# A change to a kernel

A Trainium2 kernel in Tile for eight cores. Each change is traced through the code before it is run; then its result is given, and at the end why.

## The inputs

From the reference program:

~~~python
D_MODEL = 1024
BATCH = 1
SEQ = 512
DEPTH = 1
D_RNN = 1024
RNN_BLOCKS = 4
RNN_BW = D_RNN // RNN_BLOCKS
CONV_W = 4
LRU_C = 8.0
ATT_GROUPS = ((128, 1), (512, 4), (2048, 16))
N_GROUPS = len(ATT_GROUPS)
ATT_HEADS = 8
ATT_HEAD_DIM = 64
ATT_W = ATT_HEADS * ATT_HEAD_DIM
ATT_BLOCK = 128
OFF_XR = 0
OFF_YR = OFF_XR + D_RNN
OFF_Q = OFF_YR + D_RNN
OFF_K = OFF_Q + N_GROUPS * ATT_W
OFF_V = OFF_K + N_GROUPS * ATT_W
OFF_GA = OFF_V + N_GROUPS * ATT_W
OFF_GB = OFF_GA + D_MODEL
N_IN = OFF_GB + D_MODEL
N_EXPERTS = 32
TOP_K = 4
D_FF = D_MODEL
SWIGLU_ALPHA = 1.702
SWIGLU_LIMIT = 7.0
MOE_BLOCK = 128
PLE_DIM = 256
ALPHA = (2.0 * DEPTH) ** 0.25
BETA = (8.0 * DEPTH) ** -0.25
LN_EPS = 1e-5
kernel_name = 'hybrid_rglru_dilated_attn_moe_deepnorm'
_first_inputs = setup_float32
_narrow_inputs = setup_float32
~~~

The reference program's inputs, by name, type and shape, before any split over the cores:

~~~text
x: bfloat16 [1, 512, 1024]
p: bfloat16 [1, 1, 512, 256]
w_in: bfloat16 [1, 1024, 8704]
conv_w: bfloat16 [1, 4, 1024]
conv_b: bfloat16 [1, 1024]
w_rg: bfloat16 [1, 4, 256, 256]
b_rg: bfloat16 [1, 1024]
w_ig: bfloat16 [1, 4, 256, 256]
b_ig: bfloat16 [1, 1024]
lru_lambda: bfloat16 [1, 1024]
w_rnn_out: bfloat16 [1, 1024, 1024]
w_att_out: bfloat16 [1, 512, 1024]
w_out: bfloat16 [1, 1024, 1024]
ln1_g: bfloat16 [1, 1024]
ln1_b: bfloat16 [1, 1024]
w_router: bfloat16 [1, 1024, 32]
b_router: bfloat16 [1, 32]
w_gate: bfloat16 [1, 32, 1024, 1024]
b_gate: bfloat16 [1, 32, 1024]
w_up: bfloat16 [1, 32, 1024, 1024]
b_up: bfloat16 [1, 32, 1024]
w_down: bfloat16 [1, 32, 1024, 1024]
b_down: bfloat16 [1, 32, 1024]
ln2_g: bfloat16 [1, 1024]
ln2_b: bfloat16 [1, 1024]
w_ple: bfloat16 [1, 256, 1024]
w_ple_gate: bfloat16 [1, 1024, 1024]
b_ple_gate: bfloat16 [1, 1024]
ln3_g: bfloat16 [1, 1024]
ln3_b: bfloat16 [1, 1024]
~~~

## The kernel

This version passes the check below.

~~~python
from contextlib import ExitStack
import numpy as np
import ml_dtypes
import concourse.bass as bass
from concourse import mybir
BF = mybir.dt.bfloat16
I32 = mybir.dt.int32
F32 = mybir.dt.float32
ACT = mybir.ActivationFunctionType
ALU = mybir.AluOpType
AX = mybir.AxisListType
ALPHA = 2.0 ** 0.25
EPS = 1e-5
GROUPS = [list(range(8))]
NEG = -1.0e30
OFF_YR, OFF_Q, OFF_K, OFF_V, OFF_GA, OFF_GB = 1024, 2048, 3584, 5120, 6656, 7680
WBUFS = 16
INFLIGHT = 4
NWARM = 10
CAP = 48
ALL = ("core_a", "core_b", "hbm")
def input_shard_spec():
    return {
        "p": (None, None, ALL, None),
        "conv_w": (None, None, ("core_a", "core_b")),
        "conv_b": (None, ("core_a", "core_b")),
        "w_rg": (None, ("core_a", "core_b"), None, "hbm"),
        "w_ig": (None, ("core_a", "core_b"), None, "hbm"),
        "b_rg": (None, ALL),
        "b_ig": (None, ALL),
        "lru_lambda": (None, ALL),
        "w_gate": (None, ALL, None, None),
        "w_up": (None, ALL, None, None),
        "w_down": (None, ALL, None, None),
        "b_gate": (None, ALL, None),
        "b_up": (None, ALL, None),
    }
def _constants():
    i = np.arange(128)
    cols = {}
    cols["ident"] = np.eye(128)
    cols["tri"] = (i[:, None] < i[None, :]).astype(np.float32)
    cols["ones"] = np.ones((128, 128))
    cols["iota"] = np.tile(i[None, :], (128, 1))
    sel = np.zeros((128, 4, 64))
    for b in range(4):
        for a in range(16):
            sel[a::16, b, b * 16 + a] = 1.0
    cols["sel"] = sel.reshape(128, 256)
    cols["pair"] = 0.5 * (i[:, None] % 64 == i[None, :] % 64)
    causal = i[:, None] >= i[None, :]
    cols["m2"] = np.where(causal & ((i[:, None] - i[None, :]) % 4 == 0), 0.0, NEG)
    return cols
def kernel(tc, ins, outs):
    nc = tc.nc
    pid = nc.partition_id()
    cols = _constants()
    offs, pos = {}, 0
    for k_, v_ in cols.items():
        offs[k_] = (pos, v_.shape[1])
        pos += v_.shape[1]
    table = nc.inline_tensor(np.concatenate(list(cols.values()), 1).astype(ml_dtypes.bfloat16))
    with ExitStack() as es:
        cp = es.enter_context(tc.tile_pool(name="cp", bufs=1))
        wp = es.enter_context(tc.tile_pool(name="wp", bufs=WBUFS))
        ex = es.enter_context(tc.tile_pool(name="ex", bufs=1))
        mix = tc.tile_pool(name="mix", bufs=1)
        mx = mix.__enter__()
        ps = tc.tile_pool(name="ps", bufs=4, space=bass.MemoryType.PSUM)
        pp = ps.__enter__()
        def c(name):
            o, n = offs[name]
            return consts[:, o:o + n]
        def f2k(name):
            return mx.tile([128, 512], F32, name=name, tag="f2k", bufs=6)
        def mmt():
            return pp.tile([128, 512], F32, name="mm")
        def tpt():
            return pp.tile([128, 1024], BF, name="tp", tag="mm")
        consts = cp.tile([128, pos], BF, name="consts")
        ident = consts[:, 0:128]
        xs = [mx.tile([128, 1024], BF, name=f"xs{r}", tag="f2k", bufs=6) for r in range(4)]
        x_v = ins["x"][0].rearrange("(i r) d -> i r d", r=4)
        w_in = ins["w_in"][0]
        def load_cols(dst, off, n, eng):
            eng.dma_start(out=dst, in_=w_in[:, bass.ds(off, n)].rearrange("(k p) c -> p k c", p=128))
        vrow = ex.tile([128, 128], BF, name="vrow")
        warm = mx.tile([128, 512], BF, name="warm", tag="f2k", bufs=6)
        nc.vector.memset(warm[:], 0.0)
        vrow2 = mx.tile([128, 128], BF, name="vrow2")
        nc.vector.memset(vrow2[:], 0.0)
        nc.vector.memset(vrow[:], 0.0)
        nc.scalar.dma_start(out=ident, in_=table[:, 0:128])
        for r in range(4):
            nc.sync.dma_start(out=xs[r][:], in_=x_v[:, r, :])
        nc.scalar.copy(warm[0:1, 0:1], warm[0:1, 1:2])
        nc.scalar.dma_start(out=vrow2[0:8, :], in_=ins["conv_w"][0].rearrange("k (h p) -> (k h) p", p=128))
        nc.scalar.dma_start(out=vrow2[8:10, :], in_=ins["conv_b"][:, :].rearrange("o (h p) -> (o h) p", p=128))
        nc.gpsimd.dma_start(out=vrow2[10:11, :], in_=ins["b_rg"][:, :])
        nc.gpsimd.dma_start(out=vrow2[11:12, :], in_=ins["b_ig"][:, :])
        nc.gpsimd.dma_start(out=vrow2[12:13, :], in_=ins["lru_lambda"][:, :])
        wxr = mx.tile([128, 8, 256], BF, name="wxr")
        wq01 = mx.tile([128, 8, 128], BF, name="wq01", tag="wz", bufs=3)
        wk01 = mx.tile([128, 8, 128], BF, name="wk01", tag="wz", bufs=3)
        wyr = mx.tile([128, 8, 128], BF, name="wyr", tag="wz", bufs=3)
        wqk2 = mx.tile([128, 8, 128], BF, name="wqk2")
        wv = mx.tile([128, 8, 192], BF, name="wv")
        wga = mx.tile([128, 8, 128], BF, name="wga")
        wgb = mx.tile([128, 8, 128], BF, name="wgb")
        wrg = mx.tile([128, 2, 128], BF, name="wrg")
        wig = mx.tile([128, 2, 128], BF, name="wig")
        load_cols(wxr, (pid // 2) * 256, 256, nc.sync)
        for g in range(2):
            load_cols(wq01[:, :, g * 64:(g + 1) * 64], OFF_Q + g * 512 + pid * 64, 64, nc.sync)
        for g in range(2):
            load_cols(wk01[:, :, g * 64:(g + 1) * 64], OFF_K + g * 512 + pid * 64, 64, nc.sync)
        load_cols(wqk2[:, :, 0:64], OFF_Q + 2 * 512 + pid * 64, 64, nc.sync)
        load_cols(wqk2[:, :, 64:128], OFF_K + 2 * 512 + pid * 64, 64, nc.sync)
        nc.sync.dma_start(out=consts[:, 128:], in_=table[:, 128:])
        nc.gpsimd.dma_start(out=wrg[:], in_=ins["w_rg"][0, 0].rearrange("(k p) c -> p k c", p=128))
        nc.gpsimd.dma_start(out=wig[:], in_=ins["w_ig"][0, 0].rearrange("(k p) c -> p k c", p=128))
        for g in range(3):
            load_cols(wv[:, :, g * 64:(g + 1) * 64], OFF_V + g * 512 + pid * 64, 64, nc.sync)
        load_cols(wga, OFF_GA + pid * 128, 128, nc.sync)
        load_cols(wyr, OFF_YR + pid * 128, 128, nc.sync)
        load_cols(wgb, OFF_GB + pid * 128, 128, nc.sync)
        nc.gpsimd.dma_start(out=vrow[0:32, :], in_=ins["b_gate"][0].rearrange("e (j p) -> (e j) p", p=128))
        nc.gpsimd.dma_start(out=vrow[32:64, :], in_=ins["b_up"][0].rearrange("e (j p) -> (e j) p", p=128))
        flight = []
        def piece(dst, src):
            d = nc.sync.dma_start(out=dst, in_=src)
            if len(flight) >= INFLIGHT:
                tc.add_manual_dep(d.ins, flight[-INFLIGHT].ins.name,
                                  mybir.DependencyInfo(mybir.DependencyClass.Sync, mybir.DependencyReason.DATA),
                                  reason="bulk loads in flight")
            flight.append(d)
        def half(src, q):
            w = wp.tile([128, 8, 512], BF, name="w")
            v = src[:, q * 512:(q + 1) * 512].rearrange("(k p) n -> p k n", p=128)
            for k in range(0, 8, 2):
                piece(w[:, k:k + 2, :], v[:, k:k + 2, :])
            return w
        def big(src):
            return [half(src, q) for q in range(2)]
        def cols_of(w, k, j):
            return w[j // 4][:, k, (j % 4) * 128:(j % 4 + 1) * 128]
        w_rnn = big(ins["w_rnn_out"][0])
        w_att = wp.tile([128, 4, 1024], BF, name="w")
        for b in range(4):
            piece(w_att[:, b, :], ins["w_att_out"][0].rearrange("(r b a) n -> b r a n", r=8, b=4)[b])
        w_out = big(ins["w_out"][0])
        xr = mx.tile([128, 2, 515], BF, name="xr")
        k0 = mx.tile([128, 512], BF, name="k0")
        k1 = mx.tile([128, 512], BF, name="k1")
        nc.vector.memset(xr[:, :, 0:3], 0.0)
        nc.vector.memset(k0[64:128, :], 0.0)
        nc.vector.memset(k1[0:64, :], 0.0)
        m0 = mx.tile([128, 4, 512], BF, name="m0")
        m1 = mx.tile([128, 128], BF, name="m1")
        nc.gpsimd.memset(m0[:], 0.0)
        nc.gpsimd.memset(m1[:], 0.0)
        fill = nc.gpsimd.to_reg(NEG)
        for r in range(4):
            mv_ = m0[:, r, :].rearrange("p (r j) -> p r j", r=4)
            nc.gpsimd.affine_select(mv_, mv_, [[-1, 4], [-4, 128]], ALU.is_ge, fill, base=r, channel_multiplier=4)
            nc.gpsimd.affine_select(mv_, mv_, [[1, 4], [4, 128]], ALU.is_ge, fill, base=128 - r, channel_multiplier=-4)
        nc.gpsimd.affine_select(m1[:], m1[:], [[-1, 128]], ALU.is_ge, fill, base=0, channel_multiplier=1)
        def own_tokens(dst, src, eng):
            for q in range(2):
                eng.dma_start(out=dst[q * 64:(q + 1) * 64, :], in_=src[:, q * 512:(q + 1) * 512])
        x_own = mx.tile([128, 512], BF, name="x_own")
        own_tokens(x_own, ins["x"][0, bass.ds(pid * 64, 64), :], nc.gpsimd)
        def vec_rows(pool, nm):
            tl = pool.tile([128, 512], BF, name=nm)
            own_tokens(tl, ins[nm][:, :].to_broadcast([64, 1024]), nc.gpsimd)
            return tl
        ln1 = (vec_rows(mx, "ln1_g"), vec_rows(mx, "ln1_b"))
        wr = ex.tile([128, 8, 32], BF, name="wr")
        nc.gpsimd.dma_start(out=wr[:], in_=ins["w_router"][0].rearrange("(k p) e -> p k e", p=128))
        br = ex.tile([1, 32], BF, name="br")
        nc.gpsimd.dma_start(out=br[:], in_=ins["b_router"][:, :])
        mhalf = ex.tile([128, 1], F32, name="mhalf")
        nc.vector.memset(mhalf[:], -0.5)
        quarter = mx.tile([128, 1], F32, name="quarter")
        nc.vector.memset(quarter[:], 0.25)
        ew = [[], [], [], []]
        def load_gate_up(e):
            g_, u_ = ins["w_gate"][0, e], ins["w_up"][0, e]
            g0, u0 = half(g_, 0), half(u_, 0)
            ew[e] += [[g0, half(g_, 1)], [u0, half(u_, 1)]]
        load_gate_up(0)
        load_gate_up(1)
        ew[0].append(big(ins["w_down"][0, 0]))
        vec = mx.tile([128, 13], F32, name="vec")
        sm = mx.tile([128, 8], F32, name="sm")
        diag = mx.tile([128, 8, 128], BF, name="diag")
        xT = mx.tile([128, 8, 512], BF, name="xT")
        xc = mx.tile([128, 2, 512], BF, name="xc")
        qA = mx.tile([128, 512], BF, name="qA")
        qC = mx.tile([64, 512], BF, name="qC")
        k2 = mx.tile([64, 512], BF, name="k2")
        vv = mx.tile([128, 4, 192], BF, name="vv")
        sg = mx.tile([128, 2, 512], BF, name="sg")
        hp = mx.tile([128, 512], BF, name="hp")
        oT = mx.tile([64, 512], BF, name="oT")
        oT_v = oT[:].rearrange("p (i r) -> p r i", r=4)
        def dil(tl, r):
            return tl.rearrange("p (i r) -> p r i", r=4)[:, r, :]
        def zmm(out, wt):
            for k in range(8):
                nc.tensor.matmul(out, lhsT=wt[:, k, :], rhs=xT[:, k, :], start=(k == 0), stop=(k == 7))
        front = tc.manual_schedule(engines={mybir.EngineType.PE, mybir.EngineType.Pool})
        front.__enter__()
        pw = mmt()
        for i in range(NWARM):
            nc.tensor.matmul(pw[:], lhsT=warm[:, 0:128], rhs=warm[:], start=True, stop=True)
        for r in range(4):
            tp = tpt()
            for k in range(8):
                nc.tensor.transpose(tp[:, k * 128:(k + 1) * 128], xs[r][:, k * 128:(k + 1) * 128], ident)
            for h, cp_ in ((0, nc.vector.tensor_copy), (1, nc.scalar.copy)):
                cp_(xT[:, h * 4:(h + 1) * 4, :].rearrange("p k (i r) -> p k r i", r=4)[:, :, r, :],
                    tp[:, h * 512:(h + 1) * 512].rearrange("p (k i) -> p k i", k=4))
        for h in range(2):
            pz = mmt()
            zmm(pz[:], wxr[:, :, h * 128:(h + 1) * 128])
            nc.scalar.copy(xr[:, h, 3:515], pz[:])
        pz = mmt()
        zmm(pz[:], wq01)
        nc.vector.tensor_copy(qA[:], pz[:])
        tp = tpt()
        nc.tensor.transpose(tp[:, 0:128], vrow2[:], ident)
        nc.vector.tensor_copy(vec[:], tp[:, 0:13])
        for q in range(8):
            nc.vector.tensor_scalar(diag[:, q, :], ident, vec[:, q:q + 1], None, ALU.mult)
        pz = mmt()
        zmm(pz[:], wk01)
        nc.vector.tensor_copy(k0[0:64, :], pz[0:64, :])
        nc.vector.tensor_copy(k1[64:128, :], pz[64:128, :])
        for h in range(2):
            pz = mmt()
            for k in range(4):
                nc.tensor.matmul(pz[:], lhsT=diag[:, 2 * k + h, :], rhs=xr[:, h, k:k + 512], start=(k == 0), stop=(k == 3))
            nc.scalar.activation(xc[:, h, :], pz[:], ACT.Identity, bias=vec[:, 8 + h:9 + h])
        lam = vec[:, 12:13]
        nc.scalar.activation(sm[:, 0:1], lam, ACT.Abs)
        nc.scalar.activation(sm[:, 1:2], sm[:, 0:1], ACT.Exp, scale=-1.0)
        nc.scalar.activation(sm[:, 2:3], sm[:, 1:2], ACT.Ln, bias=1.0)
        nc.vector.tensor_scalar(sm[:, 3:4], lam, -1.0, 0.0, ALU.mult, ALU.max)
        nc.vector.tensor_add(sm[:, 4:5], sm[:, 2:3], sm[:, 3:4])
        nc.vector.tensor_scalar(sm[:, 5:6], sm[:, 4:5], -4.0, None, ALU.mult)
        nc.vector.tensor_scalar(sm[:, 6:8], vec[:, 10:12], 0.5, None, ALU.mult)
        pz = mmt()
        zmm(pz[:], wqk2)
        nc.vector.tensor_copy(qC[:], pz[0:64, :])
        nc.vector.tensor_copy(k2[:], pz[64:128, :])
        sc = {}
        def scores(r):
            s = sc[r] = pp.tile([128, 1024], F32, name="s", bufs=2)
            nc.tensor.matmul(s[:, 0:512], lhsT=ident, rhs=m0[:, r, :], start=True, stop=False)
            nc.tensor.matmul(s[:, 0:512], lhsT=dil(qA[:], r), rhs=k0[:].rearrange("p (j r) -> p r j", r=4), start=False, stop=True)
            nc.tensor.matmul(s[:, 512:640], lhsT=ident, rhs=m1[:], start=True, stop=False)
            nc.tensor.matmul(s[:, 512:640], lhsT=dil(qA[:], r), rhs=dil(k1[:], r), start=False, stop=True)
            nc.tensor.matmul(s[:, 640:768], lhsT=ident, rhs=c("m2"), start=True, stop=False)
            nc.tensor.matmul(s[:, 640:768], lhsT=dil(qC[:], r), rhs=dil(k2[:], r), start=False, stop=True)
            st = mx.tile([128, 4], F32, name="st", bufs=2)
            nc.vector.tensor_reduce(st[:, 0:1], s[:, 0:768], AX.X, ALU.max)
            nc.vector.tensor_scalar(st[:, 1:2], st[:, 0:1], -0.125, None, ALU.mult)
            pe = mx.tile([128, 768], BF, name="pe", tag="wz", bufs=3)
            nc.scalar.activation(pe[:], s[:, 0:768], ACT.Exp, bias=st[:, 1:2], scale=0.125, accum_out=st[:, 2:3])
            nc.vector.reciprocal(st[:, 3:4], st[:, 2:3])
            nc.vector.tensor_scalar(pe[:], pe[:], st[:, 3:4], None, ALU.mult)
            sc[r] = pe
        def probs_T(r):
            tp = tpt()
            for j in range(6):
                nc.tensor.transpose(tp[:, j * 128:(j + 1) * 128], sc[r][:, j * 128:(j + 1) * 128], ident)
            pt = mx.tile([128, 768], BF, name="pt", tag="wz", bufs=3)
            nc.scalar.copy(pt[:], tp[:, 0:768])
            sc[r] = pt
        def attend(r):
            po = mmt()
            for j in range(6):
                lv = vv[:, j, 0:64] if j < 4 else vv[:, r, (j - 3) * 64:(j - 2) * 64]
                nc.tensor.matmul(po[0:64, 0:128], lhsT=lv, rhs=sc[r][:, j * 128:(j + 1) * 128], start=(j == 0), stop=(j == 5))
            nc.vector.tensor_copy(oT_v[:, r, :], po[0:64, 0:128])
        def merge_gate(i, w):
            pz = mmt()
            zmm(pz[:], w)
            nc.scalar.activation(sg[:, i, :], pz[:], ACT.Tanh, scale=0.5)
            nc.vector.tensor_scalar(sg[:, i, :], sg[:, i, :], 0.5, 0.5, ALU.mult, ALU.add)
        def heat(t, n):
            for i in range(n):
                nc.tensor.matmul(t[:, 0:512], lhsT=ident, rhs=consts[:, 0:512], start=True, stop=True)
        scores(0)
        th = []
        for i, w in enumerate((wrg, wig)):
            pz = mmt()
            for h in range(2):
                nc.tensor.matmul(pz[:], lhsT=w[:, h, :], rhs=xc[:, h, :], start=(h == 0), stop=(h == 1))
            t_ = f2k(f"th{i}")
            nc.scalar.activation(t_[:], pz[:], ACT.Tanh, bias=sm[:, 6 + i:7 + i], scale=0.5)
            th.append(t_)
        a_t, bx = th
        nc.scalar.activation(a_t[:], a_t[:], ACT.Exp, bias=sm[:, 5:6], scale=sm[:, 5:6])
        a2 = f2k("a2")
        nc.vector.tensor_mul(a2[:], a_t[:], a_t[:])
        nc.scalar.activation(a2[:], a2[:], ACT.Sqrt, bias=quarter[:], scale=-0.25)
        scores(1)
        for h in range(2):
            pz = mmt()
            for r2 in range(2):
                for k in range(8):
                    nc.tensor.matmul(pz[:, r2 * 192:(r2 + 1) * 192], lhsT=dil(xT[:, k, :], 2 * h + r2), rhs=wv[:, k, :],
                                     start=(k == 0), stop=(k == 7))
            nc.scalar.copy(vv[:, 2 * h:2 * h + 2, :].rearrange("p r d -> p (r d)"), pz[:, 0:384])
        nc.vector.scalar_tensor_tensor(bx[:], bx[:], 1.0, xc[:, bass.ds(pid % 2, 1), :].rearrange("p o t -> p (o t)"),
                                       ALU.add, ALU.mult)
        probs_T(0)
        merge_gate(0, wga)
        scores(2)
        attend(0)
        probs_T(1)
        nc.vector.tensor_mul(bx[:], bx[:], a2[:])
        hh = f2k("hh")
        nc.vector.tensor_tensor_scan(hh[:], a_t[:], bx[:], 0.0, ALU.mult, ALU.add)
        pz = mmt()
        zmm(pz[:], wyr)
        yr = f2k("yr")
        y2 = f2k("y2")
        G0 = 0.7978845608028654
        nc.scalar.copy(yr[:], pz[:])
        nc.scalar.activation(y2[:], pz[:], ACT.Square)
        scores(3)
        attend(1)
        probs_T(2)
        nc.vector.tensor_scalar(y2[:], y2[:], 0.044715 * G0, G0, ALU.mult, ALU.add)
        nc.vector.tensor_mul(y2[:], y2[:], yr[:])
        nc.scalar.activation(y2[:], y2[:], ACT.Tanh)
        nc.vector.scalar_tensor_tensor(y2[:], y2[:], 1.0, yr[:], ALU.add, ALU.mult)
        nc.vector.scalar_tensor_tensor(hp[:], y2[:], 0.5, hh[:], ALU.mult, ALU.mult)
        merge_gate(1, wgb)
        attend(2)
        probs_T(3)
        ht = pp.tile([128, 1024], F32, name="s", bufs=2)
        heat(ht, 3)
        attend(3)
        g_all = mx.tile([128, 2, 8, 64], BF, name="g_all")
        h_all = mx.tile([128, 8, 64], BF, name="h_all")
        o_all = mx.tile([128, 4, 64], BF, name="o_all")
        with tc.collective(replica_groups=GROUPS, shared_outs=[g_all[:], h_all[:], o_all[:]], sems=4) as cc:
            a2a = "R p (S t) -> S p R t"
            i2 = cc.remote_dma_broadcast_einops(h_all[:], hp[:], remote_sem=cc.sems[2], rearrange=a2a)
            i0 = cc.remote_dma_broadcast_einops(g_all[:, 0], sg[:, 0, :], remote_sem=cc.sems[0], rearrange=a2a)
            i1 = cc.remote_dma_broadcast_einops(g_all[:, 1], sg[:, 1, :], remote_sem=cc.sems[1], rearrange=a2a)
            i3 = cc.remote_dma_broadcast_einops(o_all[:], oT[:], remote_sem=cc.sems[3],
                                                rearrange="R (b a) (S t) -> S (R a) b t", sizes={"a": 16})
            cc.wait_inc(cc.sems[0], i0, acquire=[g_all[:, 0]])
            cc.wait_inc(cc.sems[1], i1, acquire=[g_all[:, 1]])
            cc.wait_inc(cc.sems[2], i2, acquire=[h_all[:]])
            cc.wait_inc(cc.sems[3], i3, acquire=[o_all[:]])
        ya = mmt()
        for j in range(8):
            for k in range(8):
                nc.tensor.matmul(ya[:, j * 64:(j + 1) * 64], lhsT=cols_of(w_rnn, k, j), rhs=h_all[:, k, :],
                                 start=(k == 0), stop=(k == 7))
        t1 = f2k("t1")
        t2 = f2k("t2")
        nc.vector.tensor_mul(t1[:], ya[:], g_all[:, 0].rearrange("p r t -> p (r t)"))
        heat(ht, 10)
        yb = mmt()
        for j in range(8):
            for k in range(4):
                nc.tensor.matmul(yb[:, j * 64:(j + 1) * 64], lhsT=w_att[:, k, j * 128:(j + 1) * 128], rhs=o_all[:, k, :],
                                 start=(k == 0), stop=(k == 3))
        heat(ht, 5)
        mg = mx.tile([128, 8, 64], BF, name="mg")
        for h in range(2):
            hs = slice(h * 256, (h + 1) * 256)
            nc.vector.tensor_mul(t2[:, hs], yb[:, hs], g_all[:, 1].rearrange("p r t -> p (r t)")[:, hs])
            nc.vector.tensor_add(mg[:].rearrange("p r t -> p (r t)")[:, hs], t1[:, hs], t2[:, hs])
        pair = ex.tile([128, 128], F32, name="pair")
        nc.vector.tensor_copy(pair[:], c("pair"))
        def by_halves(out, lhs_of, w, n=8, first=True):
            for k in range(n):
                for q in range(2):
                    nc.tensor.matmul(out[q * 64:(q + 1) * 64, :], lhsT=lhs_of(k), rhs=w(k, q),
                                     start=(first and k == 0), stop=(k == n - 1))
        def layer_norm(pool, pq, res, gb, outs_):
            bs = ex.tile([128, 6], F32, name="bs", bufs=2)
            nc.vector.bn_stats(bs[:], res[:])
            mv = ex.tile([128, 8], F32, name="mv", bufs=2)
            nc.vector.bn_aggr(mv[:, 0:2], bs[:])
            nc.vector.tensor_scalar(mv[:, 1:2], mv[:, 1:2], EPS, None, ALU.add)
            nc.tensor.matmul(pq[:, 0:2], lhsT=pair[:], rhs=mv[:, 0:2], start=True, stop=True)
            nc.vector.tensor_copy(mv[:, 2:4], pq[:, 0:2])
            nc.vector.tensor_sub(mv[:, 4:5], mv[:, 0:1], mv[:, 2:3])
            nc.vector.scalar_tensor_tensor(mv[:, 5:6], mv[:, 4:5], mv[:, 4:5], mv[:, 3:4], ALU.mult, ALU.add)
            nc.gpsimd.tensor_tensor(mv[:, 6:7], mv[:, 5:6], mhalf[:], ALU.pow)
            nc.vector.scalar_tensor_tensor(res[:], res[:], mv[:, 2:3], gb[0][:], ALU.subtract, ALU.mult)
            for o in outs_:
                nc.vector.scalar_tensor_tensor(o[:], res[:], mv[:, 6:7], gb[1][:], ALU.mult, ALU.add)
        r1 = ex.tile([128, 512], F32, name="res", bufs=2)
        ph = mmt()
        by_halves(ph, lambda k: mg[:, k, :], lambda k, q: w_out[q][:, k, :])
        nc.vector.scalar_tensor_tensor(r1[:], x_own[:], ALPHA, ph[:], ALU.mult, ALU.add)
        x1 = ex.tile([128, 512], F32, name="x1")
        x1h = ex.tile([128, 512], BF, name="x1h")
        layer_norm(pp, mmt(), r1, ln1, [x1h, x1])
        ps.__exit__(None, None, None)
        mix.__exit__(None, None, None)
        mo = es.enter_context(tc.tile_pool(name="mo", bufs=1, reuse_waits="tile"))
        ps2 = tc.tile_pool(name="ps2", bufs=4, space=bass.MemoryType.PSUM, reuse_waits="tile")
        pp = ps2.__enter__()
        banks = [pp.tile([128, 512], F32, name=f"mm{i}", tag=f"mm{i}", bufs=1) for i in range(4)]
        turn = [0]
        def mm2():
            turn[0] += 1
            return banks[turn[0] % 4]
        def tp2():
            return pp.tile([128, 1024], BF, name="tp", bufs=2)
        for z in banks:
            nc.scalar.mul(z[:], consts[:, 0:512], 0.0)
        x_all = mo.tile([128, 8, 512], BF, name="x_all", tag="land")
        x1l = mo.tile([128, 512], BF, name="x1l")
        nc.vector.tensor_sub(x1l[:], x1[:], x1h[:])
        G = mo.tile([64, 32], BF, name="G")
        G_all = mo.tile([128, 4, 32], BF, name="G_all")
        ccx = tc.collective(replica_groups=GROUPS, shared_outs=[x_all[:], G_all[:]], sems=2)
        cc = ccx.__enter__()
        ix = cc.remote_dma_broadcast_einops(x_all[:], x1h[:], remote_sem=cc.sems[0],
                                            repeat="R (c a) f -> S (R a) c f", sizes={"a": 16})
        xhT = mo.tile([128, 2, 512], BF, name="xhT")
        for i, xx in enumerate((x1h, x1l)):
            tp = tp2()
            for j in range(4):
                nc.tensor.transpose(tp[:, j * 128:(j + 1) * 128], xx[:, j * 128:(j + 1) * 128], ident)
            (nc.vector.tensor_copy if i else nc.scalar.copy)(xhT[:, i, :], tp[:, 0:512])
        pl = mm2()
        nc.tensor.matmul(pl[0:64, 0:32], lhsT=c("ones")[0:1, 0:64], rhs=br[:], start=True, stop=False)
        for i in range(2):
            for j in range(4):
                for q in range(2):
                    nc.tensor.matmul(pl[0:64, 0:32], lhsT=xhT[:, i, j * 128 + q * 64:j * 128 + (q + 1) * 64],
                                     rhs=wr[:, q * 4 + j, :], start=False, stop=(i == 1 and j == 3 and q == 1))
        lg = mo.tile([64, 32], F32, name="lg")
        nc.vector.tensor_copy(lg[:], pl[0:64, 0:32])
        top = mo.tile([64, 8], F32, name="top")
        nc.vector.max(top[:], lg[:])
        msk = mo.tile([64, 32], F32, name="msk")
        nc.vector.tensor_scalar(msk[:], lg[:], top[:, 3:4], None, ALU.is_ge)
        rs = mo.tile([64, 4], F32, name="rs")
        nc.vector.tensor_scalar(rs[:, 0:1], top[:, 0:1], -1.0, None, ALU.mult)
        nc.scalar.activation(lg[:], lg[:], ACT.Exp, bias=rs[:, 0:1])
        nc.vector.tensor_mul(lg[:], lg[:], msk[:])
        nc.vector.tensor_reduce(rs[:, 1:2], lg[:], AX.X, ALU.add)
        nc.vector.reciprocal(rs[:, 2:3], rs[:, 1:2])
        g_made = nc.vector.tensor_scalar(G[:], lg[:], rs[:, 2:3], None, ALU.mult)
        ig = cc.remote_dma_broadcast_einops(G_all[:], G[:], remote_sem=cc.sems[1],
                                            repeat="R (b a) f -> S (R a) b f", sizes={"a": 16})
        at = len(flight)
        load_gate_up(2)
        tc.add_manual_dep(flight[at].ins, g_made.ins.name,
                          mybir.DependencyInfo(mybir.DependencyClass.Sync, mybir.DependencyReason.DATA),
                          reason="gates first")
        ew[1].append(big(ins["w_down"][0, 1]))
        load_gate_up(3)
        ew[2].append(big(ins["w_down"][0, 2]))
        ew[3].append(big(ins["w_down"][0, 3]))
        wple = wp.tile([128, 2, 1024], BF, name="w")
        piece(wple[:], ins["w_ple"][0].rearrange("(k p) n -> p k n", p=128))
        wpg = big(ins["w_ple_gate"][0])
        ln2 = (vec_rows(mo, "ln2_g"), vec_rows(mo, "ln2_b"))
        ln3 = (vec_rows(mo, "ln3_g"), vec_rows(mo, "ln3_b"))
        bd = mo.tile([32, 1024], BF, name="bd")
        nc.gpsimd.dma_start(out=bd[:], in_=ins["b_down"][0])
        bpg = mo.tile([1, 1024], BF, name="bpg")
        nc.gpsimd.dma_start(out=bpg[:], in_=ins["b_ple_gate"][:, :])
        p_own = mo.tile([64, 256], BF, name="p_own")
        nc.gpsimd.dma_start(out=p_own[:], in_=ins["p"][0, 0])
        cc.wait_inc(cc.sems[0], ix, acquire=[x_all[:]])
        cc.wait_inc(cc.sems[1], ig, acquire=[G_all[:]])
        ccx.__exit__(None, None, None)
        GT = mo.tile([32, 64], BF, name="GT")
        tp = tp2()
        nc.tensor.transpose(tp[0:32, 0:64], G[:], ident[0:64, 0:64])
        nc.vector.tensor_copy(GT[:], tp[0:32, 0:64])
        ht = pp.tile([128, 512], F32, name="py", bufs=2)
        heat(ht, 9)
        Gl = mo.tile([128, 4, 4], F32, name="Gl")
        nc.vector.tensor_copy(Gl[:], G_all[:, :, bass.ds(pid * 4, 4)])
        mk = mo.tile([128, 4, 4], BF, name="mk")
        nc.vector.tensor_scalar(mk[:], Gl[:], 0.0, None, ALU.is_gt)
        pc = mm2()
        for b in range(4):
            for b2 in range(b):
                nc.tensor.matmul(pc[:, b * 4:(b + 1) * 4], lhsT=c("ones"), rhs=mk[:, b2, :], start=(b2 == 0), stop=False)
            nc.tensor.matmul(pc[:, b * 4:(b + 1) * 4], lhsT=c("tri"), rhs=mk[:, b, :], start=(b == 0), stop=True)
        for b in range(4):
            nc.tensor.matmul(pc[:, 16:20], lhsT=c("ones"), rhs=mk[:, b, :], start=(b == 0), stop=(b == 3))
        tg = mo.tile([128, 4, 4], F32, name="tg")
        nc.vector.scalar_tensor_tensor(tg[:].rearrange("p b e -> p (b e)"), pc[:, 0:16], 1.0,
                                       mk[:].rearrange("p b e -> p (b e)"), ALU.add, ALU.mult)
        nc.vector.tensor_scalar(tg[:], tg[:], -1.0, None, ALU.add)
        cnt = mo.tile([1, 4], I32, name="cnt")
        nc.vector.tensor_scalar(cnt[:], pc[0:1, 16:20], 1.0, float(CAP), ALU.max, ALU.min)
        full = mo.tile([1, 6], I32, name="full")
        nc.vector.tensor_copy(full[:, 0:4], pc[0:1, 16:20])
        nc.vector.tensor_reduce(full[:, 4:5], pc[0:1, 16:20], AX.X, ALU.max)
        iota = c("iota")
        tgo = mo.tile([128, 4], F32, name="tgo")
        Gh = mo.tile([128, 4, 4], F32, name="Gh")
        nc.vector.tensor_scalar(Gh[:], Gl[:], 0.5, None, ALU.mult)
        def dyn_mm(e, out, lhsT, rhs, start, stop, wide=0):
            srs, move = width[e]
            m = nc.tensor.matmul(out.shape_from_register(srs[0]), lhsT=lhsT, rhs=rhs.shape_from_register(srs[wide]),
                                 start=start, stop=stop)
            tc.add_manual_dep(m.ins, move.ins.name,
                              mybir.DependencyInfo(mybir.DependencyClass.NoSync, mybir.DependencyReason.SCHED_ONLY),
                              reason="shape register")
        def static_mm(e, out, lhsT, rhs, start, stop):
            nc.tensor.matmul(out, lhsT=lhsT, rhs=rhs, start=start, stop=stop)
        def slots(e):
            s0 = mo.tile([128, 4, 128], BF, name="Sel", bufs=2)
            s1 = mo.tile([128, 4, 128], BF, name="SelG", bufs=2)
            if CAP < 128:
                nc.vector.memset(s0[:], 0.0)
                nc.vector.memset(s1[:], 0.0)
            for b in range(4):
                nc.vector.tensor_scalar(s0[:, b, 0:CAP], iota[:, 0:CAP], tg[:, b, e:e + 1], None, ALU.is_equal)
            for b in range(4):
                nc.vector.tensor_scalar(s1[:, b, 0:CAP], iota[:, 0:CAP], tg[:, b, e:e + 1], Gh[:, b, e:e + 1], ALU.is_equal, ALU.mult)
            return s0, s1
        def gather(e, s0, mm_):
            xg = mo.tile([128, 8, 128], BF, name="xg", bufs=2)
            for q in range(2):
                pg = mm2()
                for k4 in range(4):
                    for b in range(4):
                        mm_(e, pg[:, k4 * 128:(k4 + 1) * 128], x_all[:, q * 4 + b, k4 * 128:(k4 + 1) * 128], s0[:, b, :],
                            b == 0, b == 3)
                (nc.vector.tensor_copy if q else nc.scalar.copy)(xg[:, q * 4:(q + 1) * 4, :].rearrange("p k s -> p (k s)"), pg[:])
            return xg
        def swiglu(pg, pu, hT, q):
            gb = mo.tile([128, 512], BF, name="gb", bufs=2)
            ub = mo.tile([128, 512], BF, name="ub", bufs=2)
            tt = mo.tile([128, 512], BF, name="tt", bufs=2)
            nc.vector.tensor_scalar(gb[:], pg[:], 7.0, None, ALU.min)
            nc.scalar.activation(tt[:], gb[:], ACT.Tanh, scale=0.851)
            nc.vector.tensor_scalar(ub[:], pu[:], -7.0, 7.0, ALU.max, ALU.min)
            nc.vector.scalar_tensor_tensor(tt[:], tt[:], 1.0, gb[:], ALU.add, ALU.mult)
            nc.vector.scalar_tensor_tensor(hT[:, q * 4:(q + 1) * 4, :].rearrange("p j s -> p (j s)"), ub[:], 1.0, tt[:],
                                           ALU.add, ALU.mult)
        def gate_up(e, xg):
            hT = mo.tile([128, 8, 128], BF, name="hT", bufs=2)
            for q in range(2):
                pg, pu = mm2(), mm2()
                for (pt_, w, vo) in ((pg, ew[e][0][q], 0), (pu, ew[e][1][q], 32)):
                    for j4 in range(4):
                        j = q * 4 + j4
                        js = slice(j4 * 128, (j4 + 1) * 128)
                        for k in range(8):
                            dyn_mm(e, pt_[:, js], w[:, k, js], xg[:, k, :], k == 0, False)
                        r = vo + e * 8 + j
                        dyn_mm(e, pt_[:, js], vrow[:], ident[:, r:r + 1].to_broadcast([128, 128]), False, True, wide=1)
                swiglu(pg, pu, hT, q)
            return hT
        def down(e, hT):
            ys = mo.tile([128, 1024], BF, name="ys", bufs=3)
            for q in range(2):
                down_half(ew[e][2], hT, ys, q)
            return ys
        def down_half(wd, hT, ys, q):
            py = pp.tile([128, 512], F32, name="py", bufs=2)
            for j in range(8):
                nc.tensor.matmul(py[:], lhsT=hT[:, j, :], rhs=wd[q][:, j, :], start=(j == 0), stop=(j == 7))
            (nc.vector.tensor_copy if q else nc.scalar.copy)(ys[:, q * 512:(q + 1) * 512], py[:])
        def gates_T(s1):
            g = mo.tile([128, 4, 128], BF, name="GTe", bufs=4)
            tp = tp2()
            for b in range(4):
                nc.tensor.transpose(tp[:, b * 128:(b + 1) * 128], s1[:, b, :], ident)
            nc.vector.tensor_copy(g[:].rearrange("p b t -> p (b t)"), tp[:, 0:512])
            return g
        part = mo.tile([128, 4, 1024], BF, name="part")
        s0, s1 = slots(0)
        xg = gather(0, s0, static_mm)
        width = []
        for e in range(4):
            n = nc.tensor.value_load(cnt[0:1, e:e + 1], min_val=1, max_val=CAP)
            srs = [nc.tensor.shape_register(2 * e + i) for i in range(2)]
            width.append((srs, nc.tensor.move_shape(srs, [[(1, n)], [(0, n)]])))
        fullest = nc.values_load(full[0:1, 4:5], min_val=0, max_val=512)
        ys, GTe, hT = [], [], []
        def overflow(e, blk):
            f_hT, f_ys, f_gt = hT[2], ys[1], GTe[0]
            wg, wu, wd = ew[3][0], ew[3][1], ew[2][2]
            nc.vector.tensor_scalar(tgo[:], tg[:, :, e], float(-CAP * blk), None, ALU.add)
            for b in range(4):
                nc.vector.tensor_scalar(s0[:, b, 0:CAP], iota[:, 0:CAP], tgo[:, b:b + 1], None, ALU.is_equal)
                nc.vector.tensor_scalar(s1[:, b, 0:CAP], iota[:, 0:CAP], tgo[:, b:b + 1], Gh[:, b, e:e + 1], ALU.is_equal, ALU.mult)
            for q in range(2):
                pg = mm2()
                for k4 in range(4):
                    for b in range(4):
                        nc.tensor.matmul(pg[:, k4 * 128:(k4 + 1) * 128], lhsT=x_all[:, q * 4 + b, k4 * 128:(k4 + 1) * 128],
                                         rhs=s0[:, b, :], start=(b == 0), stop=(b == 3))
                nc.scalar.copy(xg[:, q * 4:(q + 1) * 4, :].rearrange("p k s -> p (k s)"), pg[:])
            for q in range(2):
                pg, pu = mm2(), mm2()
                for pt_, w, vo in ((pg, wg[q], 0), (pu, wu[q], 32)):
                    for j4 in range(4):
                        js = slice(j4 * 128, (j4 + 1) * 128)
                        r = vo + e * 8 + q * 4 + j4
                        for k in range(8):
                            nc.tensor.matmul(pt_[:, js], lhsT=w[:, k, js], rhs=xg[:, k, :], start=(k == 0), stop=False)
                        nc.tensor.matmul(pt_[:, js], lhsT=vrow[:], rhs=ident[:, r:r + 1].to_broadcast([128, 128]),
                                         start=False, stop=True)
                swiglu(pg, pu, f_hT, q)
            for b in range(4):
                tp = tp2()
                nc.tensor.transpose(tp[:, 0:128], s1[:, b, :], ident)
                nc.vector.tensor_copy(f_gt[:, b, :], tp[:, 0:128])
            for q in range(2):
                down_half(wd, f_hT, f_ys, q)
                for b in range(4):
                    po = mm2()
                    nc.tensor.matmul(po[:], lhsT=f_gt[:, b, :], rhs=f_ys[:, q * 512:(q + 1) * 512], start=True, stop=True)
                    sl = slice(q * 512, (q + 1) * 512)
                    nc.vector.tensor_add(part[:, b, sl], po[:], part[:, b, sl])
        def overflow_all():
            counts = [nc.values_load(full[0:1, e:e + 1], min_val=0, max_val=512) for e in range(4)]
            for e in range(4):
                with tc.If(counts[e] > CAP):
                    for w, src in ((ew[3][0], "w_gate"), (ew[3][1], "w_up"), (ew[2][2], "w_down")):
                        for q in range(2):
                            v = ins[src][0, e][:, q * 512:(q + 1) * 512].rearrange("(k p) n -> p k n", p=128)
                            nc.sync.dma_start(out=w[q][:], in_=v)
                    overflow(e, 1)
                    for blk in range(2, -(-512 // CAP)):
                        with tc.If(counts[e] > CAP * blk):
                            overflow(e, blk)
        def combine_first():
            for q in range(2):
                for b in range(4):
                    po = mm2()
                    for i in range(3):
                        nc.tensor.matmul(po[:], lhsT=GTe[i][:, b, :], rhs=ys[i][:, q * 512:(q + 1) * 512],
                                         start=(i == 0), stop=(i == 2))
                    (nc.vector.tensor_copy if b % 2 else nc.scalar.copy)(part[:, b, q * 512:(q + 1) * 512], po[:])
        for e in range(4):
            hT.append(gate_up(e, xg))
            GTe.append(gates_T(s1))
            if e < 3:
                s0, s1 = slots(e + 1)
                xg = gather(e + 1, s0, dyn_mm)
            if e > 0:
                ys.append(down(e - 1, hT[e - 1]))
        pT = mo.tile([128, 2, 64], BF, name="pT")
        tp = tp2()
        for k in range(2):
            nc.tensor.transpose(tp[:, k * 64:(k + 1) * 64], p_own[:, k * 128:(k + 1) * 128], ident[0:64, 0:64])
        nc.vector.tensor_copy(pT[:].rearrange("p k t -> p (k t)"), tp[:, 0:128])
        y3 = mo.tile([128, 1024], BF, name="ys", bufs=3)
        down_half(ew[3][2], hT[3], y3, 0)
        combine_first()
        with tc.If(fullest > CAP):
            overflow_all()
        p_all = mo.tile([128, 4, 1024], BF, name="p_all", tag="land")
        with tc.collective(replica_groups=GROUPS, shared_outs=[p_all[:]], sems=2) as cc:
            incs = []
            for q in range(2):
                sl = slice(q * 512, (q + 1) * 512)
                if q:
                    down_half(ew[3][2], hT[3], y3, 1)
                for b in range(4):
                    po = mm2()
                    nc.tensor.matmul(po[:], lhsT=GTe[3][:, b, :], rhs=y3[:, sl], start=True, stop=(b % 2 == 1))
                    if b % 2:
                        nc.vector.tensor_add(part[:, b, sl], po[:], part[:, b, sl])
                    else:
                        nc.tensor.matmul(po[:], lhsT=ident, rhs=part[:, b, sl], start=False, stop=True)
                        nc.scalar.copy(part[:, b, sl], po[:])
                incs.append(cc.remote_dma_broadcast_einops(p_all[:, :, sl], part[:, :, sl], remote_sem=cc.sems[q],
                                                           rearrange="R (S a) b f -> S (R a) b f"))
            for q in range(2):
                cc.wait_inc(cc.sems[q], incs[q], acquire=[p_all[:, :, q * 512:(q + 1) * 512]])
        ple = mo.tile([128, 512], F32, name="ple")
        pq = mm2()
        by_halves(pq, lambda k: pT[:, k, :], lambda k, q: wple[:, k, q * 512:(q + 1) * 512], n=2)
        nc.vector.tensor_scalar(ple[:], pq[:], 0.5, None, ALU.mult)
        r2 = ex.tile([128, 512], F32, name="res", bufs=2)
        ph = mm2()
        for q in range(2):
            nc.tensor.matmul(ph[q * 64:(q + 1) * 64, :], lhsT=GT[:], rhs=bd[:, q * 512:(q + 1) * 512], start=True, stop=False)
        for q in range(2):
            for b in range(4):
                nc.tensor.matmul(ph[q * 64:(q + 1) * 64, :], lhsT=c("sel")[:, b * 64:(b + 1) * 64],
                                 rhs=p_all[:, b, q * 512:(q + 1) * 512], start=False, stop=(b == 3))
        nc.vector.scalar_tensor_tensor(r2[:], x1[:], ALPHA, ph[:], ALU.mult, ALU.add)
        x2 = mo.tile([128, 512], F32, name="x2")
        x2h = mo.tile([128, 512], BF, name="x2h")
        layer_norm(pp, mm2(), r2, ln2, [x2h, x2])
        x2T = mo.tile([128, 4, 128], BF, name="x2T")
        tp = tp2()
        for j in range(4):
            nc.tensor.transpose(tp[:, j * 128:(j + 1) * 128], x2h[:, j * 128:(j + 1) * 128], ident)
        nc.vector.tensor_copy(x2T[:].rearrange("p k t -> p (k t)"), tp[:, 0:512])
        r3 = ex.tile([128, 512], F32, name="res", bufs=2)
        ph = mm2()
        for q in range(2):
            nc.tensor.matmul(ph[q * 64:(q + 1) * 64, :], lhsT=c("ones")[0:1, 0:64], rhs=bpg[:, q * 512:(q + 1) * 512],
                             start=True, stop=False)
        by_halves(ph, lambda k: x2T[:, k % 4, (k // 4) * 64:(k // 4 + 1) * 64], lambda k, q: wpg[q][:, k, :], first=False)
        tt = mo.tile([128, 512], F32, name="tg3")
        nc.scalar.activation(tt[:], ph[:], ACT.Tanh, scale=0.5)
        nc.vector.scalar_tensor_tensor(tt[:], tt[:], 1.0, ple[:], ALU.add, ALU.mult)
        nc.vector.scalar_tensor_tensor(r3[:], x2[:], ALPHA, tt[:], ALU.mult, ALU.add)
        xo = mo.tile([128, 512], BF, name="xo")
        layer_norm(pp, mm2(), r3, ln3, [xo])
        every = mo.tile([128, 8, 512], BF, name="every", tag="land")
        with tc.collective(replica_groups=GROUPS, shared_outs=[every[:]], sems=1) as cc:
            inc = cc.remote_dma_broadcast_einops(every[:], xo[:], remote_sem=cc.sems[0],
                                                 repeat="R (c a) f -> S (R a) c f", sizes={"a": 16})
            cc.wait_inc(cc.sems[0], inc, acquire=[every[:]])
        o_v = outs[0][0].rearrange("(r b a) d -> b r a d", r=8, b=4)
        for b in range(4):
            for q in range(2):
                (nc.sync if b % 2 else nc.scalar).dma_start(out=o_v[b][:, :, q * 512:(q + 1) * 512], in_=every[:, q * 4 + b, :])
        front.__exit__(None, None, None)
        ps2.__exit__(None, None, None)
~~~

## The check

Each version is built for the chip and then run in the instruction-level simulator with its race detector on. The run must end, and the outputs must be finite and agree with the reference within bounds. A version can fail by a data race, a semaphore race, a deadlock, NaN or inf, wrong values, a read of memory that it has not written, or a refusal by the build. The simulator fills memory that was never written with NaN and refuses most reads of bytes that still belong to an earlier tile. Tile gives a tile its slot at its first write; tiles of one tag take their slots in the order in which the code first writes them, while other ready work may be reordered; a deadlock over slots is found when the kernel is built. The race detector takes semaphore waits and drains, with what follows from them, as order. Queue order serves between TensorE's matmuls and transposes, except in the row-tile case below; on another engine it does not order a compute instruction's write after an earlier compute instruction's read, whatever the distance. It also counts as data races, when nothing orders them, two engines on one PSUM bank and 32-partition quadrant, reads included; two matmuls from different row tiles of one tiling mode into one bank and quadrant; and two Pool instructions in which different Q7 cores both read or both write the same 16 partitions, the cores being counted from each operand's start partition. A wait on an engine's compute instruction covers its earlier compute instructions. Most reads of SBUF or PSUM bytes last written under another tensor's name are refused, padding included.

## Change 1, to the kernel above

~~~diff
--- before.py
+++ after.py
@@ -506,7 +506,6 @@
         nc.vector.tensor_scalar(cnt[:], pc[0:1, 16:20], 1.0, float(CAP), ALU.max, ALU.min)
         full = mo.tile([1, 6], I32, name="full")
         nc.vector.tensor_copy(full[:, 0:4], pc[0:1, 16:20])
-        nc.vector.tensor_reduce(full[:, 4:5], pc[0:1, 16:20], AX.X, ALU.max)
         iota = c("iota")
         tgo = mo.tile([128, 4], F32, name="tgo")
         Gh = mo.tile([128, 4, 4], F32, name="Gh")
@@ -566,7 +565,7 @@
                 swiglu(pg, pu, hT, q)
             return hT
         def down(e, hT):
-            ys = mo.tile([128, 1024], BF, name="ys", bufs=3)
+            ys = mo.tile([128, 1024], BF, name="ys", bufs=4)
             for q in range(2):
                 down_half(ew[e][2], hT, ys, q)
             return ys
@@ -590,10 +589,16 @@
             n = nc.tensor.value_load(cnt[0:1, e:e + 1], min_val=1, max_val=CAP)
             srs = [nc.tensor.shape_register(2 * e + i) for i in range(2)]
             width.append((srs, nc.tensor.move_shape(srs, [[(1, n)], [(0, n)]])))
+        mka = mo.tile([128, 4, 32], BF, name="mka")
+        nc.vector.tensor_scalar(mka[:], G_all[:], 0.0, None, ALU.is_gt)
+        pa = mm2()
+        for b in range(4):
+            nc.tensor.matmul(pa[:, 0:32], lhsT=c("ones"), rhs=mka[:, b, :], start=(b == 0), stop=(b == 3))
+        nc.vector.tensor_reduce(full[:, 4:5], pa[0:1, 0:32], AX.X, ALU.max)
         fullest = nc.values_load(full[0:1, 4:5], min_val=0, max_val=512)
         ys, GTe, hT = [], [], []
-        def overflow(e, blk):
-            f_hT, f_ys, f_gt = hT[2], ys[1], GTe[0]
+        def overflow(e, blk, ov):
+            f_hT, f_ys, f_gt = hT[3], y3, GTe[0]
             wg, wu, wd = ew[3][0], ew[3][1], ew[2][2]
             nc.vector.tensor_scalar(tgo[:], tg[:, :, e], float(-CAP * blk), None, ALU.add)
             for b in range(4):
@@ -627,19 +632,30 @@
                     po = mm2()
                     nc.tensor.matmul(po[:], lhsT=f_gt[:, b, :], rhs=f_ys[:, q * 512:(q + 1) * 512], start=True, stop=True)
                     sl = slice(q * 512, (q + 1) * 512)
-                    nc.vector.tensor_add(part[:, b, sl], po[:], part[:, b, sl])
+                    nc.vector.tensor_add(ov[:, b, sl], po[:], ov[:, b, sl])
         def overflow_all():
             counts = [nc.values_load(full[0:1, e:e + 1], min_val=0, max_val=512) for e in range(4)]
+            ov, got = (t[:].rearrange("p k n -> p (k n)").rearrange("p (b n) -> p b n", b=4) for t in ew[3][2])
+            nc.vector.memset(ov, 0.0)
             for e in range(4):
                 with tc.If(counts[e] > CAP):
                     for w, src in ((ew[3][0], "w_gate"), (ew[3][1], "w_up"), (ew[2][2], "w_down")):
                         for q in range(2):
                             v = ins[src][0, e][:, q * 512:(q + 1) * 512].rearrange("(k p) n -> p k n", p=128)
                             nc.sync.dma_start(out=w[q][:], in_=v)
-                    overflow(e, 1)
+                    overflow(e, 1, ov)
                     for blk in range(2, -(-512 // CAP)):
                         with tc.If(counts[e] > CAP * blk):
-                            overflow(e, blk)
+                            overflow(e, blk, ov)
+            with tc.collective(replica_groups=GROUPS, shared_outs=[got], sems=1) as cc:
+                inc = cc.remote_dma_broadcast_einops(got, ov, remote_sem=cc.sems[0], rearrange="R (S a) b f -> S (R a) b f")
+                cc.wait_inc(cc.sems[0], inc, acquire=[got])
+            po = mm2()
+            for q in range(2):
+                for b in range(4):
+                    nc.tensor.matmul(po[q * 64:(q + 1) * 64, :], lhsT=c("sel")[:, b * 64:(b + 1) * 64],
+                                     rhs=got[:, b, q * 512:(q + 1) * 512], start=(b == 0), stop=(b == 3))
+            nc.vector.scalar_tensor_tensor(x1[:], po[:], 1.0 / ALPHA, x1[:], ALU.mult, ALU.add)
         def combine_first():
             for q in range(2):
                 for b in range(4):
@@ -661,12 +677,14 @@
         for k in range(2):
             nc.tensor.transpose(tp[:, k * 64:(k + 1) * 64], p_own[:, k * 128:(k + 1) * 128], ident[0:64, 0:64])
         nc.vector.tensor_copy(pT[:].rearrange("p k t -> p (k t)"), tp[:, 0:128])
-        y3 = mo.tile([128, 1024], BF, name="ys", bufs=3)
+        front.__exit__(None, None, None)
+        front = tc.manual_schedule(engines={mybir.EngineType.PE, mybir.EngineType.Pool, mybir.EngineType.Activation,
+                                            mybir.EngineType.DVE})
+        front.__enter__()
+        y3 = mo.tile([128, 1024], BF, name="ys", bufs=4)
         down_half(ew[3][2], hT[3], y3, 0)
         combine_first()
-        with tc.If(fullest > CAP):
-            overflow_all()
-        p_all = mo.tile([128, 4, 1024], BF, name="p_all", tag="land")
+        p_all = wp.tile([128, 4, 1024], BF, name="w")
         with tc.collective(replica_groups=GROUPS, shared_outs=[p_all[:]], sems=2) as cc:
             incs = []
             for q in range(2):
@@ -689,6 +707,8 @@
         pq = mm2()
         by_halves(pq, lambda k: pT[:, k, :], lambda k, q: wple[:, k, q * 512:(q + 1) * 512], n=2)
         nc.vector.tensor_scalar(ple[:], pq[:], 0.5, None, ALU.mult)
+        with tc.If(fullest > CAP):
+            overflow_all()
         r2 = ex.tile([128, 512], F32, name="res", bufs=2)
         ph = mm2()
         for q in range(2):
~~~

### Trace

1. The hunks in order.
 - The `tensor_reduce` into `full[:, 4:5]` from `pc` goes.
 - `ys` grows from 3 to 4 slots in `down`.
 - `mka` (256 bytes a partition) and `pa = mm2()` are added. `full[:, 4:5]` becomes the maximum over 32 experts.
 - `overflow` takes `ov`; its scratch becomes `hT[3]`, `y3`, `GTe[0]`, and its sum goes to `ov`.
 - `overflow_all` views the two tiles of `ew[3][2]` as `ov` and `got`, clears `ov`, runs a one-semaphore collective, reduces with `sel` and adds to `x1`.
 - `front` is closed and reopened with Activation and DVE. `y3` takes tag `ys`, bufs 4.
 - `p_all` moves from tag `land` to `wp` tag `w`. The `If` moves below the `ple` computation.

2. Is `full[:, 4:5]` written before `nc.values_load(full[0:1, 4:5]...)`? The new reduce stands just above it and reads `pa[0:1, 0:32]`. The four matmuls have `lhsT` [128,128], `rhs=mka[:, b, :]` [128,32] and output [128,32], start at b=0, stop at b=3. `G_all` is [128,4,32] and fully acquired earlier. Columns 0 to 3 still come from `tensor_copy(full[:, 0:4], pc[0:1, 16:20])`. VectorE reads one PSUM input, as it may. Every byte that is read has a writer.

3. Must all cores agree on the `If`? A collective sits inside it, so a core that skipped it would leave its peers waiting. `G_all` holds all 512 tokens' gates on every core, so the 32 counts and their maximum agree everywhere. With 512*4/32 = 64 tokens per expert on average, the maximum is at least about 64 > 48, so the branch is normally taken by all eight. The inner `tc.If(counts[e] > CAP)` differs by core but encloses no collective. No core is left alone.

4. Bank rotation. `pl` is turn 1, `pc` 2, gather(0) turns 3 and 4, `pa` 5 (bank 1), and expert 0's first gate pair takes 6 and 7. The banks stay single tiles, so Tile orders each reuse. Columns that `dyn_mm` does not reach keep finite old values, counts of at most 512 included. They land in slots whose selection entries are zero. PSUM totals 4 + 2 `tp` + 2 `py` = 8 banks, unchanged.

5. SBUF space in bytes per partition, rounding to 32.
 - `cp` 2048; `wp` 16*8192 = 131072.
 - `ex`: 256+512+64+32+512+64+64+4096+2048+1024 = 8672.
 - `mo`: `land` 8192, `x1l` 1024, `G`/`G_all` 320, `xhT` 2048, router smalls 320, norm rows 4096, `bd`/`bpg` 4096, `p_own` 512, `GT` 128, count smalls 320, `Sel`/`SelG` 4096, `xg` 4096, `hT` 4096, swiglu 6144, `ys` 8192, `GTe` 4096, `part` 8192, `pT` 256, `ple` 2048, `x2` group 4096, `tg3`/`xo` 3072, `mka` 256: 69696.
 - The sum is 211488. The Trainium skill's SBUF page gives about 208 KiB usable. It fits by about 1,300 bytes. `mix` is closed before `mo` opens.

6. Does `p_all` find a `wp` slot? Earlier tiles of tag `w`: `w_rnn` 2, `w_att` 1, `w_out` 2, experts 0 and 1 eight, down 0 two (15), gate/up 2 four (19), down 1 two (21), gate/up 3 four (25), down 2 two (27), down 3 two (29), `wple` (30), `wpg` two (32). `p_all` is the 33rd, with 16 slots. Those kept live for overflow or the tail are 22 to 32, eleven tiles. Five slots, of tiles 17 to 21, are free once `gate_up(2)` and `down(1)` have run, both above. Size is 4*1024*2 = 8192 bytes. No slot cycle arises.

7. Can a peer write `p_all` or `got` while the owner still reads weights there? Both are named in `shared_outs`, and the collective's ready signal waits for the local accesses to that memory. For `got`, the last reader is `down_half(ew[3][2], hT[3], y3, 1)`, above the `If`. The dependency closes it.

8. Is `ov` overwritten too early? It is the first tile of `ew[3][2]`, read by `down_half(..., y3, 0)` before `combine_first`. `memset(ov, 0.0)` writes all 4096 bf16 elements before `tensor_add(ov[:, b, sl], po[:], ov[:, b, sl])`. `wd` is `ew[2][2]`, `wg`/`wu` are `ew[3][0]`/`ew[3][1]`; none alias `ov` or `got`. The sum has one PSUM and one SBUF input.

9. Scratch inside `overflow`: `hT[3]` and `y3` were last read in the `p_all` loop and `GTe[0]` in `combine_first`, all earlier in the code. `s0`, `s1`, `xg` are expert 3's, with columns 48 to 127 still zero. At blk=1 slots 48 to 95 are taken; at blk=10, 480 up to 511. With `ys` at 4 slots, `ys[0..2]` and `y3` never share one. `y3` is bound before `overflow_all()` is called, so the closure resolves.

10. Arithmetic. The collective maps "R (S a) b f -> S (R a) b f", as for `p_all`; eight sources fill 16 partitions each, so `got` is whole. `po[q*64:(q+1)*64, :]` sums with `sel`, and each `start` clears only its own two quadrants. `x1 += po / ALPHA`, then `r2 = x1*ALPHA + ph` gives x1*ALPHA + po + ph. `x1l` and `x1h` were formed long before. The overflow is counted once, as `part` no longer receives it.

11. Ordering under the new `front`: Activation and DVE now run as written. Each instruction there waits only on earlier code or on a peer at the same stage, so order as written makes no cycle. `every` now follows `x_all` on `land`; its last reader is the overflow gather, above it.

12. How semaphores of a collective inside an `If` are allocated and reset is not printed, and the Trainium skill does not say. Nothing printed reuses `cc.sems[0]` across scopes; one increment target and one wait stand in the scope.

13. Nothing found on the printed lines leads to a failure. The riskiest new access is the remote write into `got` over live weights, closed by `shared_outs=[got]` after the last `down_half`, with the uniform `fullest` guarding it. The narrow space margin and the collective under a branch remain as residual doubt. The forecast is that the check is passed.

Verdict before the run: it passes the check (chance of passing: 73 in 100).

### Result

The version passed the check.

## Why change 1 passed

A near version deadlocked:

~~~text
concourse.bass_interp.DeadlockException: Deadlock detected!
Tile ys_2038 (needed by I-2048, InstTensorCopy from kernel.py::576) is waiting for a slot of tag 'ys' (without tag= or offset=, a tile's tag is its name) of pool 'mo' (bufs=3); all of that tag's slots are held by ys_1584, ys_1820, ys_2009.
If the tiles on a line above must be live at the same time, raise bufs= for their tag or give some of them another tag.
Core 0, ins I-2052, InstTensorCopy from kernel.py::666 deadlocked waiting for instruction I-2048, InstTensorCopy from kernel.py::576 to start in instruction I-2052
[cut]
~~~

From that version to this one:

~~~diff
--- before.py
+++ after.py
@@ -566,5 +566,5 @@
             return hT
         def down(e, hT):
-            ys = mo.tile([128, 1024], BF, name="ys", bufs=3)
+            ys = mo.tile([128, 1024], BF, name="ys", bufs=4)
             for q in range(2):
                 down_half(ew[e][2], hT, ys, q)
@@ -682,5 +682,5 @@
                                             mybir.EngineType.DVE})
         front.__enter__()
-        y3 = mo.tile([128, 1024], BF, name="ys", bufs=3)
+        y3 = mo.tile([128, 1024], BF, name="ys", bufs=4)
         down_half(ew[3][2], hT[3], y3, 0)
         combine_first()
~~~

The place most easily broken is `y3`, written by `down_half(ew[3][2], hT[3], y3, 0)` before `combine_first()` reads `ys[0]`, `ys[1]` and `ys[2]`. Four tiles are live at once, and `bufs=4` in `down` and at `y3` gives each a slot.

The near version differs only in `bufs=3`. Its message names `ys_2038` waiting while three `ys` tiles hold every slot, and I-2052 waiting for I-2048 to start. Line 576 is the copy in `down_half` and line 666 the copy in `combine_first`. I-2048 is the first write of the fourth `ys` tile, so it is the `y3` evacuation by `nc.scalar.copy` at `q` = 0; I-2052, three matmuls later, is the first `combine_first` copy, also ScalarE at `b` = 0. The reopened `front` now holds Activation to code order, so that copy cannot pass I-2048. `combine_first` makes eight `po` results in four `mm2` banks, so its matmuls cannot finish unless copies free banks; the `ys` tiles stay held and the cycle closes.

The kernel before the change also had `bufs=3` with `y3` first. It was protected because `front` listed only PE and Pool, so ScalarE copies of `combine_first` could go ahead of the `y3` copy.

The deciding rule is in the message: tiles that must be live together need that many slots. The scheduling half comes from the code's `engines=` set.

On a chip. No chip run of this version is shown, and a pass in the simulator leaves that open.

The trace in hindsight. The forecast was right. Step 9 decided most: "With `ys` at 4 slots, `ys[0..2]` and `y3` never share one" is true, but it was used for overflow scratch. Step 11 concluded that code order on Activation and DVE makes no cycle without testing slot waits, the point the near version breaks; the cause is therefore only partly reached.

Recounted: 211488 bytes against about 208 KiB, 33 tiles of tag `w` with eleven live, turn 5 for `pa`, eight `po` results in `combine_first`.

Step 12 rested on semaphore handling that is not printed and step 7 on an unprinted ready signal. The result settles, for the simulator, the space margin and the collective inside the `If`.

To carry over. When an engine is added to a manual schedule, count the tiles of each tag that are live where a new tile is first written on that engine: if the slot is freed only by work that cannot finish unless an evacuation standing later on the same engine frees a bank, the order as written deadlocks; among the cures are one more slot for the tag, another tag for some of the tiles, or leaving the engine out of the schedule.
